# A change to a kernel

A Trainium2 kernel in Tile. Each change is traced through the code before it is run; then its result is given, and at the end why.

## The inputs

From the reference program:

~~~python
D_MODEL = 1024
BATCH = 1
SEQ = 256
DEPTH = 1
N_HEADS_ATTN = 8
HEAD_DIM = 64
ATTN_WIDTH = N_HEADS_ATTN * HEAD_DIM
MOBA_BLOCK = 256
MOBA_TOPK = 3
Q_CHUNK = 32
ROPE_THETA = 500000.0
ROT_DIM = HEAD_DIM // 4
CONV_WIDTH = 512
CONV_K = 3
N_BRANCH = 2
IN_COLS = 3 * ATTN_WIDTH + 3 * CONV_WIDTH + N_BRANCH * D_MODEL
N_GROUPS = 4
EXPERTS_PER_GROUP = 8
N_EXPERTS = N_GROUPS * EXPERTS_PER_GROUP
TOPK_IN_GROUP = 2
D_EXPERT = 512
MOE_BLOCK = 128
N_MOD = 6
EPS = 1e-6
PLE_DIM = 256
HG_HEADS = 4
HG_DK = 128
HG_DV = 128
HG_KW = HG_HEADS * HG_DK
HG_VW = HG_HEADS * HG_DV
HG_CHUNK = 64
FOX_HEADS = 8
FOX_DH = 64
FOX_W = FOX_HEADS * FOX_DH
FOX_BLOCK = 128
D_FF = ((-(-8 * D_MODEL // 3) + 255) // 256) * 256
OFF_HG_Q = 0
OFF_HG_F = OFF_HG_Q + HG_KW
OFF_HG_I = OFF_HG_F + HG_KW
OFF_HG_G = OFF_HG_I + HG_VW
OFF_FOX_Q = OFF_HG_G + HG_VW
OFF_FOX_K = OFF_FOX_Q + FOX_W
OFF_FOX_V = OFF_FOX_K + FOX_W
OFF_FOX_F = OFF_FOX_V + FOX_W
OFF_GATE = OFF_FOX_F + FOX_HEADS
def setup_inputs(seed=0):
    out = dict(first_inputs(seed))
    for name, value in second_inputs(seed + 1).items():
        if name != "x":
            out[name + "_2"] = value
    return out
def setup_inputs(seed=0):
    import zlib
    import numpy as np
    out = dict(_drawn_inputs(seed))
    spreads = {}
    factors = {'g_norm1': 4.88,
     'g_norm2': 12.185,
     'g_q': 38.724,
     'g_k': 33.949,
     'conv_b': 37.905,
     'b_rg': 200.0,
     'b_re': 64.0,
     'norm_mix_g_2': 5.412,
     'hg_lb_logits_2': 8.0,
     'hg_onorm_g_2': 31.927,
     'fox_q_norm_g_2': 168.137,
     'fox_k_norm_g_2': 184.277,
     'norm_ffn_g_2': 23.02,
     'norm_ple_g_2': 200.0,
     'p_2': 10.075,
     'w_ple_gate_2': 21.269,
     'w_ple_proj_2': 10.056,
     'fox_f_bias_2': 7.11}
    for name, (base, spread) in spreads.items():
        noise = np.random.default_rng([zlib.crc32(name.encode()), seed]).standard_normal(out[name].shape)
        drawn = base * np.exp(spread * noise) if base else spread * noise
        out[name] = __import__('jax').numpy.asarray(drawn.astype(out[name].dtype))
    for name, factor in factors.items():
        out[name] = (out[name] * factor).astype(out[name].dtype)
    return out
~~~

## The kernel

This version passes the check below. Parts that the changes do not touch are left out, as marked.

~~~python
from contextlib import ExitStack
import numpy as np
import concourse.bass as bass
import concourse.tile as tile
from concourse import mybir
F32 = mybir.dt.float32
F32R = mybir.dt.float32r
BF16 = mybir.dt.bfloat16
I32 = mybir.dt.int32
AF = mybir.ActivationFunctionType
OP = mybir.AluOpType
AX = mybir.AxisListType
PSUM = bass.MemoryType.PSUM
P = 128
T = 256
D = 1024
NE = 32
CAP = 64
EPS = 1e-6
NEG = -1.0e30
D_FF = 2816
RAW, SPL = 7, 4
RING_KINDS = ["w"] * 4 + ["r"] * RAW + ["s"] * SPL + ["w"] * 2
PLE_AT = 1, 1
RING = len(RING_KINDS)
LN_EXP = "natural_log_exp_and_others"
TABLES = {AF.Ln: LN_EXP, AF.Exp: LN_EXP, AF.Abs: LN_EXP, AF.Sigmoid: "sigmoid_and_others",
          AF.Silu: "silu_and_others"}
INPUTS = [
    "x", "c", "w_ada", "b_ada", "g_norm1", "g_norm2", "w_in", "g_q", "g_k", "conv_w", "conv_b",
    "w_pa", "w_pb", "w_o", "w_rg", "b_rg", "w_re", "b_re", "w1", "w3", "w2", "p_2",
    "norm_mix_g_2", "w_in_2", "hg_lb_logits_2", "hg_onorm_g_2", "fox_f_bias_2",
    "fox_q_norm_g_2", "fox_k_norm_g_2", "w_branch_a_2", "w_branch_b_2", "w_out_2",
    "norm_ffn_g_2", "w_ffn_gate_2", "w_ffn_up_2", "w_ffn_down_2", "norm_ple_g_2",
    "w_ple_gate_2", "w_ple_proj_2",
]
def shape_constants():
    parts, at = [], {}
    def put(name, a):
        a = np.asarray(a, np.float32).reshape(P, -1)
        at[name] = (sum(q.shape[1] for q in parts), a.shape[1])
        parts.append(a)
    i = np.arange(P)
    put("ident", np.eye(P))
    put("every32", (i % 32 == 0).astype(np.float32))
    put("causal", np.where(i[None, :] <= i[:, None], 0.0, NEG))
    put("before", (i[:, None] < i[None, :]).astype(np.float32))
    pos = np.arange(T, dtype=np.float32)
    inv = (np.float32(500000.0) ** (-np.arange(0, 16, 2, dtype=np.float32) / np.float32(16)))
    ang = (pos[:, None] * inv[None, :].astype(np.float32)).astype(np.float32)
    cos, sin = np.cos(ang).reshape(2, P, 8), np.sin(ang).reshape(2, P, 8)
# ... lines 52 to 62 left out
    put("levels", np.tile(lv, (4, 1, 1)))
# ... lines 64 to 68 left out
CONSTS, CONST_AT = shape_constants()
FIRST = sum(CONST_AT["every32"])
class Kernel:
    def __init__(self, ctx, tc, A, out, dbg=None, stop=None):
        self.tc, self.nc, self.A, self.out = tc, tc.nc, A, out
        self.scratch = tc.nc.dram_tensor("scratch", (NE, P, 4), F32, kind="Internal").ap()
        self.dbg = dbg or {}
        self.stop = stop
        pool = lambda name, bufs, **k: ctx.enter_context(tc.tile_pool(name=name, bufs=bufs, **k))
# ... lines 78 to 89 left out
    def raw(self):
        return self.raw_p.tile([P, 2048], F32, tag="raw", name="raw")
    def work(self, name="w", dt=F32):
        return self.wk.tile([P, 1024], dt, tag="wk", name=name)
    def spare(self, name):
        return self.wk.tile([P, 1024], F32, tag="xs", name=name, bufs=2)
    def half(self, name, dt=F32, n=512):
        return self.hf.tile([P, n], dt, tag="hf", name=name)
    def mm(self, dt=F32):
        return self.ps_mm.tile([P, 512], dt, tag="mm", name="mm")
    def pa(self):
        return self.ps_a.tile([P, 512], F32, tag="pa", name="pa")
    def at(self):
        return self.ps_b.tile([P, 512], F32, tag="pb", name="pb")
    def act(self, out, in_, func, **kw):
        nc, tc = self.nc, self.tc
        kept = mybir.DependencyInfo(mybir.DependencyClass.NoSync, mybir.DependencyReason.DATA)
        if TABLES[func] != self.tables:
            self.tables = TABLES[func]
            load = nc.scalar.preload_act_table_set(self.tables)
            if self.last_act is not None:
                tc.add_manual_dep(load.ins, self.last_act, kept, reason="order of activation tables")
            self.last_act = load.ins.name
        i = nc.scalar.activation(out=out, in_=in_, func=func, **kw)
        if self.last_act is not None:
            tc.add_manual_dep(i.ins, self.last_act, kept, reason="order of activation tables")
        self.last_act = i.ins.name
    def small(self, shape, name, bufs=None, dt=F32):
        return self.sm.tile(shape, dt, tag=name, name=name, **({"bufs": bufs} if bufs else {}))
    def c(self, name):
        o, n = CONST_AT[name]
        return self.cst[:, o:o + n]
    def dump(self, name, ap, dst=None):
        if name in self.dbg:
            self.nc.sync.dma_start(dst(self.dbg[name]) if dst else self.dbg[name], ap)
    def load_cols(self, W, c0, nk, ncol):
        return self.load_rows(W, 0, nk, c0, ncol)
    def load_rows(self, W, k0, nk, c0, ncol, ahead=False):
        key = (W.tensor.name, W.offset, k0, nk, c0, ncol)
        if key in self.loaded:
            return self.loaded.pop(key)
        r = self.raw()
        v = r[:, :nk * ncol].rearrange("p (k c) -> p k c", k=nk)
        self.nc.sync.dma_start(
            v, W[k0 * P:(k0 + nk) * P, c0:c0 + ncol].rearrange("(k p) c -> p k c", p=P))
        if ahead:
            self.loaded[key] = v
        return v
    def split_w(self, v):
        nc = self.nc
        a, b = v.shape[1], v.shape[2]
        hi = self.spl_p.tile([P, a, b], F32R, tag="hi", name="hi")
        lo = self.spl_p.tile([P, a, b], F32R, tag="lo", name="lo")
        nc.scalar.activation(out=hi, in_=v, func=AF.Copy)
        nc.vector.tensor_tensor(out=lo, in0=v, in1=hi.bitcast(F32), op=OP.subtract)
        return hi, lo
    def split_x(self, src, hi, lo):
        nc = self.nc
        nc.scalar.activation(out=hi, in_=src, func=AF.Copy)
        nc.vector.tensor_tensor(out=lo, in0=src, in1=hi.bitcast(F32), op=OP.subtract)
    def mm3(self, out, l, r, first, last, skip=False):
        nc = self.nc
        (lh, ll), (rh, rl) = l, r
        kw = {"skip_group_check": True} if skip else {}
        nc.tensor.matmul(out, lh, rh, start=first, stop=False, **kw)
        nc.tensor.matmul(out, lh, rl, start=False, stop=False, **kw)
        nc.tensor.matmul(out, ll, rh, start=False, stop=last, **kw)
    def stat(self, W, cols, xT, nk, consume):
        wide = 2048 // nk
        for c0 in range(cols[0], cols[1], wide):
            v = self.load_cols(W, c0, nk, min(wide, cols[1] - c0))
            for o in range(0, v.shape[2], 256):
                j = (c0 + o - cols[0]) // 256
                yield from self.stat_unit(v[:, :, o:o + 256], xT, nk, lambda ps: consume(j, ps))
    def stat_unit(self, v, xT, nk, consume):
        sub = 1024 // nk
        ps = self.mm()
        parts = {}
        for h in range(2):
            c = h * 128 // sub
            if c not in parts:
                parts[c] = self.split_w(v[:, :, c * sub:(c + 1) * sub])
            hi, lo = parts[c]
            o = (h * 128) % sub
            for k in range(nk):
                self.mm3(ps[:, h * 256:(h + 1) * 256], (hi[:, k, o:o + 128], lo[:, k, o:o + 128]), xT(k),
                         k == 0, k == nk - 1)
            if h == 1:
                consume(ps)
            yield
    def moving(self, W, c0, xT, nk, consume, split=()):
        split = list(split)
        ps = [self.mm(), self.mm()]
        for k0 in range(0, nk, 4):
            v = None if split else self.load_rows(W, k0, 4, c0, 512)
            last = k0 + 4 == nk
            parts = [self.split_w(v[:, s:s + 2, :]) for s in (0, 2)] if last else None
            order = [(t, s) for t in range(2) for s in (0, 2)] if last else [(t, s) for s in (0, 2) for t in range(2)]
            for i, (t, s) in enumerate(order):
                if not last and t == 0:
                    hi, lo = split.pop(0) if v is None else self.split_w(v[:, s:s + 2, :])
                elif last:
                    hi, lo = parts[s // 2]
# ... lines 193 to 199 left out
                if i % 2:
                    yield
    @staticmethod
    def weave(main, side, pace=1.0):
        due = 0.0
        for _ in main:
            due += pace
            while due >= 1.0:
                next(side, None)
                due -= 1.0
        for _ in side:
            pass
    @staticmethod
    def run_all(*gens):
        for g in gens:
            for _ in g:
                pass
# ... lines 217 to 229 left out
    def square_sum(self, ss, t, h, x=None):
        sq = self.half("sq")
        self.nc.scalar.activation(out=sq, in_=(x or self.xres)[t][:, h * 512:(h + 1) * 512], func=AF.Square,
                                  accum_out=ss[:, t, h:h + 1])
    def row_rstd(self, ss):
        s = self.small([P, 2], "rss2")
        self.nc.vector.tensor_tensor(out=s, in0=ss[:, :, 0], in1=ss[:, :, 1], op=OP.add)
        return self.rstd(s, D, [P, 2])
    def sums(self):
        return self.small([P, 2, 2], "rss")
    def operands(self, name="hT"):
        hi = [self.work(name + "h", F32R) for _ in range(2)]
        lo = [self.work(name + "l", F32R) for _ in range(2)]
        def xT(k):
            s = slice((k % 4) * 256, (k % 4) * 256 + 256)
            return hi[k // 4][:, s], lo[k // 4][:, s]
        return xT
# ... lines 247 to 262 left out
    def rstd_rows(self, r, name):
        nc = self.nc
        ps = self.at()
        for t in range(2):
            nc.tensor.matmul(ps[:, t * P:(t + 1) * P], r[:, t:t + 1].to_broadcast([P, P]), self.c("ident"),
                             start=True, stop=True)
        R = self.half(name)[:, 0:T]
        nc.scalar.activation(out=R, in_=ps[:, 0:T], func=AF.Copy)
        return R.unsqueeze(1).to_broadcast([P, 2, T])
    def first_norm(self):
# ... lines 273 to 284 left out
        for q0 in (0, 2):
            turned = []
            for q in (q0, q0 + 1):
# ... lines 288 to 293 left out
                turned.append(ps.rearrange("p (k t) -> p k t", k=2))
            yield
            for q, p3 in enumerate(turned):
                d = self.xnT[q0 // 2][:, 2 * q:2 * q + 2, :]
                if q == 0:
                    nc.vector.tensor_copy(d, p3)
                else:
                    nc.scalar.activation(out=d, in_=p3, func=AF.Copy)
            yield
    def modulate(self, ks, scale, shift, xT):
        nc = self.nc
        for k in ks:
            hi, lo = xT(k)
            x = self.xnT[k // 4][:, k % 4]
            f = self.half("hTf")[:, 0:T]
            nc.scalar.activation(out=hi, in_=x, func=AF.Identity, scale=scale[:, k:k + 1], bias=shift[:, k:k + 1])
            nc.vector.tensor_scalar(out=f, in0=x, scalar1=scale[:, k:k + 1], scalar2=shift[:, k:k + 1],
                                    op0=OP.mult, op1=OP.add)
            nc.vector.tensor_tensor(out=lo, in0=f, in1=hi.bitcast(F32), op=OP.subtract)
    def rows_of(self, name, groups, queue):
        n = sum(g[2] for g in groups)
        vec = self.const.tile([n, P], F32, name=name)
        o = 0
        for label, a, m in groups:
            a = a[0] if len(a.shape) == 3 else a
            queue.dma_start(vec[o:o + m], a.rearrange("a (k p) -> (a k) p", p=P))
            self.vat[label] = name, o, m
            o += m
        return vec
    def to_cols(self, name, vec):
        n = vec.shape[0]
        ps = self.at()
        self.nc.tensor.transpose(ps[:, :n], vec, self.c("ident")[:n, :n])
        self.cols[name] = self.const.tile([P, n], F32, name=name + "c")
        self.nc.vector.tensor_copy(self.cols[name], ps[:, :n])
    def consts(self):
        nc, A = self.nc, self.A
        self.vat, self.cols = {}, {}
        self.cin = self.const.tile([P, 8], F32, name="cin")
        nc.scalar.dma_start(self.cin, A["c"].rearrange("a (p k) -> (a p) k", k=8))
        self.cst = self.const.tile([P, CONSTS.shape[1]], F32, name="cst")
        nc.scalar.dma_start(self.cst[:, 0:FIRST], A["consts"][:, 0:FIRST])
        self.vec1 = self.rows_of("vec1", [("b1", A["b_ada"][:, 0:2048], 16), ("g_norm1", A["g_norm1"], 8)], nc.scalar)
        self.xres = [self.const.tile([P, D], F32, name=f"xres{t}") for t in range(2)]
# ... lines 338 to 340 left out
        sc = self.const.tile([P, 8], F32, name="silu_c")
        self.act(out=sc, in_=self.cin, func=AF.Silu)
        self.cb = self.const.tile([P, 8, 32], F32, name="cb")
        nc.vector.tensor_copy(self.cb, sc.unsqueeze(2).to_broadcast([P, 8, 32]))
    def consts_next(self):
        nc, A = self.nc, self.A
        self.wrt = self.const.tile([P, 8, 64], F32, name="wrt")
        nc.vector.memset(self.wrt, 0.0)
        nc.sync.dma_start(self.cst[:, FIRST:], A["consts"][:, FIRST:])
        self.gqk = self.const.tile([P, 2, 64], F32, name="gqk")
        self.gfx = self.const.tile([P, 2, 64], F32, name="gfx")
        self.gon = self.const.tile([P, 128], F32, name="gon")
        self.brt = self.const.tile([P, 36], F32, name="brt")
        self.fbias = self.const.tile([8, 1], F32, name="fbias")
        def spread(dst, name, n):
            nc.sync.dma_start(dst, A[name].to_broadcast([P, n]))
# ... lines 357 to 370 left out
    def consts_late(self):
        nc = self.nc
        tile_ = lambda name: self.const.tile([P, P], BF16, name=name)
        self.mask, self.identb, self.bef, self.one = (tile_(n) for n in ("maskb", "identb", "bef", "oneb"))
        self.to_cols("vec2", self.vec2)
        self.gn2c = self.col("g_norm2")
        self.lbs = self.lower_bound()
        nc.vector.tensor_scalar(out=self.gfx[:, 0], in0=self.gfx[:, 0], scalar1=0.125, scalar2=None, op0=OP.mult)
        nc.vector.tensor_copy(self.mask, self.c("causal"))
        nc.vector.tensor_copy(self.identb, self.c("ident"))
        nc.vector.tensor_copy(self.bef, self.c("before"))
        nc.vector.memset(self.one, 1.0)
    def col(self, name):
        tile_, o, n = self.vat[name]
        return self.cols[tile_][:, o:o + n]
    def ada_load(self, j):
        w = self.A["w_ada"][0].rearrange("(p k) c -> p k c", k=8)
        out = []
        for half in range(2):
            v = self.raw().rearrange("p (k c) -> p k c", k=4)
            self.nc.sync.dma_start(v, w[:, 4 * half:4 * half + 4, 512 * j:512 * j + 512])
            out.append(v)
        return out
    def ada_product(self, v):
        nc = self.nc
        ps = self.pa()
        for half in range(2):
            for g in range(4):
                nc.tensor.matmul(ps[32 * g:32 * g + 32], self.cb[:, 4 * half + g, :], v[half][:, g, :],
                                 start=half == 0, stop=half == 1, tile_position=(0, 32 * g))
            yield
        row = self.half("adarow")
        nc.vector.tensor_copy(row, ps)
        self.ada_row = row
    def ada_cols(self, j, row, cols):
        nc = self.nc
        ps = self.at()
        for m in range(4):
            nc.tensor.matmul(ps[:, m:m + 1], row[:, m * P:(m + 1) * P], self.c("every32"), start=True, stop=True)
        o = 4 * (j % 6)
        nc.vector.tensor_tensor(out=cols[:, 4 * (j % 2):4 * (j % 2) + 4], in0=ps[:, 0:4],
                                in1=self.col("b1" if j < 4 else "b2")[:, o:o + 4], op=OP.add)
    def ada(self, j, cols=None, rows=None):
        nc = self.nc
        if rows is not None:
            b = self.half("brow")
            nc.gpsimd.dma_start(b, self.A["b_ada"][:, 512 * j:512 * j + 512].to_broadcast([P, 512]))
        self.run_all(self.ada_product(self.ada_load(j)))
        if cols is not None:
            self.ada_cols(j, self.ada_row, cols)
        else:
            ps = self.at()
            nc.tensor.matmul(ps, self.c("every32").to_broadcast([P, P]), self.ada_row, start=True, stop=True)
            nc.vector.tensor_tensor(out=rows[:, 512 * (j % 2):512 * (j % 2) + 512], in0=ps, in1=b, op=OP.add)
    def head_norm(self, ps, gain, dst, rms=None):
        nc = self.nc
        sq = self.half("hsq")
        nc.scalar.activation(out=sq, in_=ps, func=AF.Square, **({} if rms is None else {"scale": rms}))
        ss = self.small([P, 8], "hss")
        nc.vector.tensor_reduce(out=ss, in_=sq.rearrange("p (h d) -> p h d", h=8), axis=AX.X, op=OP.add)
# ... lines 431 to 450 left out
    def att_prep(self, qk, crow=None):
# ... lines 452 to 457 left out
        if crow is None:
            kT = self.work("kT").rearrange("p (h t) -> p h t", h=4)
            key = lambda h: kT[:, h // 2, :]
        else:
            kz = [self.work("kz").rearrange("p (h t) -> p h t", h=4) for _ in range(2)]
            for i, z in enumerate(kz):
# ... lines 464 to 471 left out
        def put(dst, p4, s, z):
            nc.vector.tensor_copy(dst[0:64, 0:4:2, s], p4[0:64, 2 * z:2 * z + 2])
            nc.scalar.activation(out=dst[64:128, 1:4:2, s], in_=p4[64:128, 2 * z:2 * z + 2], func=AF.Copy)
        for t in range(2):
            s = slice(t * P, (t + 1) * P)
            for half in range(2):
# ... lines 478 to 485 left out
                elif crow is None:
                    nc.vector.tensor_copy(kT[:, :, s], p4)
                else:
                    for z in range(2):
                        put(kz[z], p4, s, z)
                yield
    def attention(self, qk, vt, crow=None, ccol=None):
        nc = self.nc
        ident = self.c("ident")
        yield from self.att_prep(qk, crow)
        qz, key = self.att_q, self.att_key
        mx, nb, sm, rs = (self.small([P, 2, 8], n, 2) for n in ("a_mx", "a_nb", "a_sm", "a_rs"))
        units = [(0, range(0, 4)), (0, range(4, 8))] + [(1, range(2 * i, 2 * i + 2)) for i in range(4)]
        def scores(i):
            t, hs = units[i]
            L = P * (t + 1)
            ps = self.pa()
            pv = ps.rearrange("p (h s) -> p h s", h=len(hs))
            for i, h in enumerate(hs):
                o = pv[:, i, :]
                nc.tensor.matmul(o, qz[h // 4][:, h % 4, t * P:(t + 1) * P], key(h)[:, 0:L], start=True, stop=True)
                nc.tensor.matmul(o[:, L - P:L], self.identb, self.mask, start=False, stop=True,
                                 skip_group_check=True)
            return pv
        def softmax(i, pv):
            t, hs = units[i]
            n = len(hs)
            L = P * (t + 1)
            hsl = slice(hs[0], hs[0] + n)
            nc.vector.tensor_reduce(out=mx[:, t, hsl], in_=pv, axis=AX.X, op=OP.max)
            if ccol is None:
                nc.vector.tensor_scalar(out=nb[:, t, hsl], in0=mx[:, t, hsl], scalar1=-0.125, scalar2=None,
                                        op0=OP.mult)
                scale = 0.125
            else:
                cc = ccol[:, t, hsl]
                nc.vector.tensor_tensor(out=mx[:, t, hsl], in0=mx[:, t, hsl], in1=cc, op=OP.add)
# ... lines 523 to 533 left out
        def turn(pr):
            ps = self.at()
            pt = self.half("a_pt")
            for b in range(4):
                nc.tensor.transpose(ps[:, b * P:(b + 1) * P], pr[:, b * P:(b + 1) * P], ident)
            nc.scalar.activation(out=pt, in_=ps, func=AF.Copy)
            return pt
# ... lines 541 to 543 left out
            ps = self.at()
            o = ps[:, 0:n * 64].rearrange("p (j t) -> p j t", j=n // 2)
            for i, h in enumerate(hs):
                e = 64 * (h % 2)
                for k in range(t + 1):
                    c = i * P * (t + 1) + k * P
                    nc.tensor.matmul(o[e:e + 64, i // 2, :], vt[:, k, 64 * h:64 * h + 64], pt[:, c:c + P],
                                     start=k == 0, stop=k == t)
            s = slice(t * P, (t + 1) * P)
            j = hs[0] // 2
            self.split_x(o, self.att_hi[:, j:j + n // 2, s], self.att_lo[:, j:j + n // 2, s])
        sc = scores(0)
        yield
        for i in range(6):
            nx = scores(i + 1) if i < 5 else None
            pr = softmax(i, sc)
            yield
            pt = turn(pr)
            yield
            values(i, pt)
            yield
            sc = nx
    def att_new(self):
        hi = self.work("ath", F32R).rearrange("p (k t) -> p k t", k=4)
        lo = self.work("atl", F32R).rearrange("p (k t) -> p k t", k=4)
        self.att_hi, self.att_lo = hi, lo
        return lambda k: (hi[:, k, :], lo[:, k, :])
    def merge(self, gate, Wa, ya, Wb, yb):
        nc = self.nc
        mh = [self.work("mh", F32R) for _ in range(2)]
        ml = [self.work("ml", F32R) for _ in range(2)]
        wa = wb = None
        for j in range(4):
            sig = [gate(br, j) for br in range(2)]
            if j % 2 == 0:
                wa = self.load_cols(Wa, j * 256, 4, 512)
                wb = self.load_cols(Wb, j * 256, 4, 512)
            o = (j % 2) * 256
            for w, y, s in ((wb, yb, sig[1]), (wa, ya, sig[0])):
                def cons(ps):
                    nc.vector.tensor_tensor(out=s, in0=ps, in1=s, op=OP.mult)
                self.run_all(self.stat_unit(w[:, :, o:o + 256], y, 4, cons))
            nc.vector.tensor_tensor(out=sig[0], in0=sig[0], in1=sig[1], op=OP.add)
            d = slice((j % 2) * 512, (j % 2) * 512 + 512)
            self.split_x(sig[0], mh[j // 2][:, d], ml[j // 2][:, d])
        def xT(k):
            s = slice((k % 4) * 256, (k % 4) * 256 + 256)
            return mh[k // 4][:, s], ml[k // 4][:, s]
        return xT
    def start(self, w_in, sc1, sh1, hT, proj):
        nc = self.nc
        w = {2: self.ada_load(2), 0: self.ada_load(0)}
        v = [self.load_rows(w_in, 0, 4, 512 * i, 512) for i in range(2)]
        for j in (3, 1):
            w[j] = self.ada_load(j)
        for i in range(2):
            self.load_rows(w_in, 4, 4, 512 * i, 512, ahead=True)
        def scale(h, row):
            k = slice(4 * h, 4 * h + 4)
            self.ada_cols(2 + h, row, sc1)
            nc.vector.scalar_tensor_tensor(out=sc1[:, k], in0=sc1[:, k], scalar=1.0, in1=self.col("g_norm1")[:, k],
                                           op0=OP.add, op1=OP.mult)
        self.to_cols("vec1", self.vec1)
        norm = self.first_norm()
        self.run_all(self.ada_product(w[2]))
        scale(0, self.ada_row)
        a = self.ada_product(w[0])
        next(a)
        next(norm)
        next(norm)
        self.run_all(a)
        q = proj(0, [self.split_w(v[0][:, s:s + 2]) for s in (0, 2)])
        self.ada_cols(0, self.ada_row, sh1)
        next(norm)
        self.modulate((0, 1), sc1, sh1, hT)
        next(q)
        self.modulate((2, 3), sc1, sh1, hT)
        next(q)
        next(norm)
        k = proj(1, [self.split_w(v[1][:, s:s + 2]) for s in (0, 2)])
        a, b = self.ada_product(w[3]), self.ada_product(w[1])
        self.run_all(a)
        row = self.ada_row
        self.run_all(b)
        scale(1, row)
        self.ada_cols(1, self.ada_row, sh1)
        self.modulate((4, 5, 6, 7), sc1, sh1, hT)
        for _ in range(2):
            next(k)
        return q, k
    def block1(self):
        nc, A = self.nc, self.A
        w_in = A["w_in"][0]
        col = lambda n: self.const.tile([P, 8], F32, name=n)
# ... lines 638 to 647 left out
        self.consts_late()
        self.run_all(*proj)
        self.run_all(self.moving(w_in, 1024, hT, 8,
                                 lambda t, ps: nc.scalar.activation(out=vt[:, t], in_=ps, func=AF.Copy)))
        for t in range(2):
            self.rope(t, qk[t])
            self.dump("qk1", qk[t], lambda d: d[t])
        ya = self.att_new()
        ybh = self.work("ybh", F32R)
        ybl = self.work("ybl", F32R)
        cv = {}
        def conv(j, ps):
            i, m = divmod(j, 2)
            if i == 0:
                cv["x", m] = self.half("cx")
                nc.scalar.activation(out=cv["x", m], in_=ps, func=AF.Copy)
            elif i == 1:
                u = self.half("cu", n=516).rearrange("p (j t) -> p j t", j=2)
                nc.vector.memset(u[:, :, 0:2], 0.0)
                nc.vector.tensor_tensor(out=u[:, :, 2:258], in0=ps.rearrange("p (j t) -> p j t", j=2),
                                        in1=cv["x", m].rearrange("p (j t) -> p j t", j=2), op=OP.mult)
                y = self.half("cy")
                for jj in range(2):
                    k = 2 * m + jj
                    s = slice(jj * 256, jj * 256 + 256)
                    w = [self.col("conv_w")[:, 4 * q + k:4 * q + k + 1] for q in range(3)]
                    nc.vector.tensor_scalar(out=y[:, s], in0=u[:, jj, 0:256], scalar1=w[0], scalar2=None, op0=OP.mult)
                    for q in (1, 2):
                        nc.vector.scalar_tensor_tensor(out=y[:, s], in0=u[:, jj, q:q + 256], scalar=w[q],
                                                       in1=y[:, s], op0=OP.mult, op1=OP.add)
                cv["y", m] = y
            else:
                y = cv["y", m]
                for jj in range(2):
                    k = 2 * m + jj
                    s = slice(jj * 256, jj * 256 + 256)
                    nc.vector.scalar_tensor_tensor(out=y[:, s], in0=y[:, s],
                                                   scalar=self.col("conv_b")[:, k:k + 1], in1=ps[:, s],
                                                   op0=OP.add, op1=OP.mult)
                d = slice(m * 512, m * 512 + 512)
                self.split_x(y, ybh[:, d], ybl[:, d])
        yb = lambda k: (ybh[:, k * 256:(k + 1) * 256], ybl[:, k * 256:(k + 1) * 256])
        row = {n: self.work(n) for n in ("ga1", "ga2")}
        self.ga2 = row["ga2"]
        conv_at = [(0, 0), (1, 2), (2, 1)]
        ada = [(4, dict(rows=row["ga1"])), (5, dict(rows=row["ga1"])), (6, dict(cols=self.sh2c)),
               (7, dict(cols=self.sh2c)), (8, dict(cols=self.sc2c)), (9, dict(cols=self.sc2c)),
               (10, dict(rows=row["ga2"])), (11, dict(rows=row["ga2"]))]
        def main():
            n = 0
            for i, b in conv_at:
                for j in range(2):
                    c0 = 1536 + 512 * b + 256 * j
                    yield from self.stat(w_in, (c0, c0 + 256), hT, 8, lambda _, ps: conv(2 * i + j, ps))
                    if (i, j) == PLE_AT:
                        yield from self.ple_proj()
                    for jj, kw in ada[n:n + (2 if n >= 4 else 1)]:
                        self.ada(jj, **kw)
                        n += 1
                        yield
        self.weave(main(), self.attention(qk, vt), 1.2)
        self.router_weights()
        def gate(br, j):
            v = self.load_cols(w_in, 3072 + br * D + j * 256, 8, 256)
            s = self.half("sig")
            self.run_all(self.stat_unit(v, hT, 8, lambda ps: self.act(out=s, in_=ps, func=AF.Sigmoid)))
            return s
        mT = self.merge(gate, A["w_pa"][0], ya, A["w_pb"][0], yb)
        ga1 = row["ga1"]
        ss = self.sums()
        self.x1 = [self.work("x1") for _ in range(2)]
        x1T = [self.spare("x1T") for _ in range(2)]
        for h in range(2):
            for k0 in (0, 4):
                self.load_rows(A["w_o"][0], k0, 4, 512 * h, 512, ahead=True)
        self.fetch_experts(4)
        for h in range(2):
            s = slice(h * 512, h * 512 + 512)
            def fin(t, ps):
                tmp = self.half("res")
                nc.vector.tensor_tensor(out=tmp, in0=ps, in1=ga1[:, s], op=OP.mult)
                x1 = self.x1[t]
                nc.vector.tensor_tensor(out=x1[:, s], in0=self.xres[t][:, s], in1=tmp, op=OP.add)
                ps = self.at()
                for j in range(4):
                    nc.tensor.transpose(ps[:, j * P:(j + 1) * P], x1[:, h * 512 + j * P:h * 512 + (j + 1) * P],
                                        self.c("ident"))
                self.square_sum(ss, t, h, self.x1)
                d = x1T[h].rearrange("p (j t) -> p j t", j=4)[:, :, t * P:(t + 1) * P]
                nc.vector.tensor_copy(d, ps.rearrange("p (j t) -> p j t", j=4))
                nc.gpsimd.tensor_copy(self.xres[t][:, s], x1[:, s])
            self.run_all(self.moving(A["w_o"][0], 512 * h, mT, 8, fin))
        for t in range(2):
            self.dump("x1", self.x1[t], lambda d: d[t])
        self.rstd2 = self.const.tile([P, 2], F32, name="rstd2")
        nc.vector.tensor_copy(self.rstd2, self.row_rstd(ss))
        self.router(x1T, self.rstd2)
    def router_weights(self):
        nc = self.nc
        self.g2c = g = self.const.tile([P, 8], F32, name="g2c")
        nc.vector.scalar_tensor_tensor(out=g, in0=self.sc2c, scalar=1.0, in1=self.gn2c, op0=OP.add,
                                       op1=OP.mult)
        ps = self.at()
        for k in range(8):
            nc.tensor.matmul(ps[:, 0:36], self.sh2c[:, k:k + 1].to_broadcast([P, P]), self.wrt[:, k, 0:36], start=k == 0,
                             stop=k == 7)
        nc.vector.tensor_tensor(out=self.brt, in0=ps[:, 0:36], in1=self.brt, op=OP.add)
        nc.vector.tensor_tensor(out=self.wrt, in0=self.wrt, in1=g.unsqueeze(2).to_broadcast([P, 8, 64]), op=OP.mult)
    def router(self, x1T, r):
# ... lines 757 to 765 left out
        self.lg = self.const.tile([P, 2, 36], F32, name="lg")
# ... lines 767 to 771 left out
    def routing(self):
# ... lines 773 to 775 left out
        t_ = lambda name, shape, dt=F32: self.const.tile(shape, dt, name=name)
        B = lambda a, n: a.unsqueeze(2).to_broadcast([P, 2, n])
        gl = lg[:, :, 0:4]
        def first_max(val, n, tag):
            m = t_("m" + tag, [P, 2])
            v.tensor_reduce(out=m, in_=val, axis=AX.X, op=OP.max)
            oh = t_("oh" + tag, [P, 2, n])
            v.tensor_tensor(out=oh, in0=val, in1=B(m, n), op=OP.is_equal)
            v.tensor_tensor(out=oh, in0=oh, in1=self.c(f"down{n}").unsqueeze(1).to_broadcast([P, 2, n]), op=OP.mult)
            f = t_("f" + tag, [P, 2])
            v.tensor_reduce(out=f, in_=oh, axis=AX.X, op=OP.max)
            v.tensor_tensor(out=oh, in0=oh, in1=B(f, n), op=OP.is_equal)
            return m, oh
# ... lines 789 to 845 left out
    def fetch_experts(self, n):
        while len(self.expert_q) < n and self.expert_next < len(self.expert_order):
# ... lines 848 to 857 left out
            for j, tag in enumerate(("hi", "lo")):
                if kind == "w":
                    v = self.work("ew").rearrange("p (k c) -> p k c", k=2)
                else:
                    v = self.spl_p.tile([P, 2, 512], F32, tag=tag, name=tag)
# ... lines 863 to 865 left out
    def expert_tile(self):
        v = self.expert_q.pop(0)
        self.fetch_experts(RING)
        return v
    def plan_experts(self):
        A = self.A
        self.expert_q, self.expert_order, self.expert_next = [], [], 0
        for e in range(0, NE, 2):
            for W, k0, c0 in ((A["w1"], 0, 0), (A["w1"], 4, 0), (A["w3"], 0, 0), (A["w3"], 4, 0), (A["w2"], 0, 0),
                              (A["w2"], 0, 512)):
                for i in range(2):
                    self.expert_order.append((W[0][e + i, k0 * P:(k0 + 4) * P], c0))
    def gather(self, E, X):
        nc = self.nc
        for k0 in (0, 4):
            ps = self.pa() if k0 else self.at()
            for k in range(k0, k0 + 4):
                o = ps[:, (k - k0) * P:(k - k0 + 1) * P]
                for t in range(2):
                    nc.tensor.matmul(o, self.x1[t][:, k * P:(k + 1) * P], E[:, t], start=t == 0, stop=t == 1)
                if k % 2:
                    nc.scalar.activation(out=X(k), in_=o, func=AF.Identity, scale=self.g2c[:, k:k + 1],
                                         bias=self.sh2c[:, k:k + 1])
                else:
                    nc.vector.tensor_scalar(out=X(k), in0=o, scalar1=self.g2c[:, k:k + 1],
                                            scalar2=self.sh2c[:, k:k + 1], op0=OP.mult, op1=OP.add)
    def moe(self):
# ... lines 893 to 895 left out
        X = self.moe_in(0)
        for e in range(0, NE, 2):
# ... lines 898 to 900 left out
            E = self.half("moeE")[:, 0:T].rearrange("p (t c) -> p t c", t=2)
# ... lines 902 to 907 left out
            if e + 2 < NE:
                X = self.moe_in(e + 2)
            self.moe_down(hid, ET, ws)
    def moe_in(self, e):
        Er = self.half("moeEr")[:, 0:T].rearrange("p (t c) -> p t c", t=2)
        for t in range(2):
            for i in range(2):
                self.nc.vector.tensor_scalar(out=Er[:, t, i * CAP:(i + 1) * CAP], in0=self.c("iota")[:, 0:CAP],
                                             scalar1=self.slot[:, t, e + i:e + i + 1], scalar2=self.rstd2[:, t:t + 1],
                                             op0=OP.is_equal, op1=OP.mult)
        X = self.spare("moeX").rearrange("p (k c) -> p k c", k=8)
        self.gather(Er, lambda k: X[:, k])
        return X
    def moe_back(self, e, E):
# ... lines 922 to 927 left out
        ET = self.half("moeET", F32R)[:, 0:T]
# ... lines 929 to 970 left out
    def scatter(self, ET, yh, yl, sl):
        nc = self.nc
        for t in range(2):
            ps = self.pa()
            nc.tensor.matmul(ps, ET[:, t * P:(t + 1) * P], yh, start=True, stop=False)
            nc.tensor.matmul(ps, ET[:, t * P:(t + 1) * P], yl, start=False, stop=True)
            nc.vector.tensor_tensor(out=self.xres[t][:, sl], in0=self.xres[t][:, sl], in1=ps, op=OP.add)
    def moe_overflow(self):
        nc, tc = self.nc, self.tc
        cnt = nc.values_load(self.maxcnt[0:1, 0:1], min_val=0, max_val=T)
        with tc.If(cnt > CAP):
            sw = self.half("ov_sw")[:, 0:4 * NE].rearrange("p (e j) -> p e j", j=4)
            for t in range(2):
                nc.vector.tensor_copy(sw[:, :, t], self.slot[:, t])
                nc.vector.tensor_copy(sw[:, :, 2 + t], self.We[:, t])
            nc.sync.dma_start(self.scratch.rearrange("e p j -> p e j"), sw)
            with tc.For_i(0, NE, 1) as e:
                self.overflow_expert(e)
    def overflow_expert(self, e):
        nc, A = self.nc, self.A
        col = self.small([P, 4], "ov_col")
        nc.sync.dma_start(col, self.scratch[bass.ds(e, 1)].rearrange("a p j -> p (a j)"))
        def piece(W, k, c0):
            v = self.half("ov_w")
            nc.sync.dma_start(v, W[bass.ds(e, 1), k * P:(k + 1) * P, c0:c0 + 512].rearrange("a p c -> p (a c)"))
            return v
        for off in (CAP, CAP + P):
# ... lines 998 to 1005 left out
            X = [self.half("ov_X").rearrange("p (k j) -> p k j", k=4) for _ in range(2)]
# ... lines 1007 to 1010 left out
            ET = self.half("ov_ET", F32R)
# ... lines 1012 to 1044 left out
    def block2(self):
        nc, A = self.nc, self.A
# ... lines 1047 to 1053 left out
        r = self.const.tile([P, 2], F32, name="rstd3")
        nc.vector.tensor_copy(r, self.row_rstd(ss))
        R = self.rstd_rows(r, "rrow")
# ... lines 1057 to 1059 left out
        def eat_q(j, ps):
            s = slice(j * 512, j * 512 + 512)
            a = self.half("hgq_")
            nc.vector.tensor_tensor(out=three(a), in0=three(ps), in1=R, op=OP.mult)
            self.act(out=qs[:, s], in_=a, func=AF.Sigmoid)
            nc.vector.tensor_tensor(out=qs[:, s], in0=a, in1=qs[:, s], op=OP.mult)
        def eat_f(j, ps):
            s = slice(j * 512, j * 512 + 512)
            nc.vector.tensor_tensor(out=three(fs[:, s]), in0=three(ps), in1=R, op=OP.mult)
            self.act(out=fs[:, s], in_=fs[:, s], func=AF.Sigmoid)
        self.run_all(self.stat(w, (512, 1024), hT, 8, eat_f), self.stat(w, (0, 512), hT, 8, eat_q))
        qk = [self.work("fqk") for _ in range(2)]
        vt = self.work("fvt").rearrange("p (t c) -> p t c", t=2)
        hg = {}
        def fox_in():
            for i in range(2):
                yield from self.moving(w, 2048 + 512 * i, hT, 8, lambda t, ps: self.head_norm(
                    ps, self.gfx[:, i], qk[t][:, 512 * i:512 * i + 512], r[:, t:t + 1]))
            hg["c"] = self.fox_decay(w, hT, R)
            yield from self.moving(w, 3072, hT, 8, lambda t, ps: nc.scalar.activation(
                out=vt[:, t], in_=ps, func=AF.Copy, scale=r[:, t:t + 1]))
        self.weave(fox_in(), self.hgrn_scores(qs, fs, self.lbs, hg), 1.0)
# ... lines 1082 to 1084 left out
        crow, ccol = hg["c"]
        yb = self.att_new()
        ya = {}
        def rest_in():
            for c0, d in ((1024, vi), (1536, sg)):
                yield from self.moving(w, c0, hT, 8, lambda t, ps: nc.scalar.activation(
                    out=d[:, t], in_=ps, func=AF.Copy, scale=r[:, t:t + 1]))
            for br in range(2):
                for j in range(4):
                    g = gates[2 * br + j // 2][:, (j % 2) * 512:(j % 2) * 512 + 512]
                    c0 = 3592 + br * D + j * 256
                    yield from self.stat(w, (c0, c0 + 256), hT, 8,
                                         lambda _, ps: nc.vector.tensor_tensor(out=three(g), in0=three(ps), in1=R,
                                                                               op=OP.mult))
        def chains():
            att = self.attention(qk, vt, crow, ccol)
            for _ in range(12):
                next(att)
                yield
            o = yield from self.hgrn_out(hg, vi, sg)
            yield from att
            yield from self.hgrn_gate(o, sg, ya)
        self.weave(rest_in(), chains(), 1.25)
        for g in gates:
            self.act(out=g, in_=g, func=AF.Sigmoid)
        mT = self.merge(lambda br, j: gates[2 * br + j // 2][:, (j % 2) * 512:(j % 2) * 512 + 512],
                        A["w_branch_a_2"][0], ya["x"], A["w_branch_b_2"][0], yb)
        hT = self.operands("fT")
        ss = self.sums()
        self.residual(A["w_out_2"][0], mT, hT, ss)
        for t in range(2):
            self.dump("x3", self.xres[t], lambda d: d[t])
        hT, r = self.ffn(hT, self.row_rstd(ss))
        for h in range(2):
            s = slice(h * 512, h * 512 + 512)
            def fin(t, ps):
                g = self.half("res")
                self.act(out=g, in_=ps, func=AF.Sigmoid, scale=r[:, t:t + 1])
                nc.vector.tensor_tensor(out=g, in0=g, in1=self.proj[t][:, s], op=OP.mult)
                nc.vector.tensor_tensor(out=g, in0=g, in1=self.xres[t][:, s], op=OP.add)
                nc.sync.dma_start(self.out[0, t * P:(t + 1) * P, s], g)
            self.run_all(self.moving(A["w_ple_gate_2"][0], 512 * h, hT, 8, fin))
    def residual(self, W, xT, hT, ss):
        nc = self.nc
        for h in range(2):
            s = slice(h * 512, h * 512 + 512)
            def fin(t, ps):
                nc.vector.tensor_tensor(out=self.xres[t][:, s], in0=self.xres[t][:, s], in1=ps, op=OP.add)
                if t == 1:
                    self.turned(hT, h, self.col("norm_ffn_g_2"))
                self.square_sum(ss, t, h)
            self.run_all(self.moving(W, 512 * h, xT, 8, fin))
    def lower_bound(self):
        nc = self.nc
        l = self.col("hg_lb_logits_2").rearrange("p (a h) -> p a h", a=2)
        m = self.const.tile([P, 4], F32, name="lbm")
        nc.vector.tensor_tensor(out=m, in0=l[:, 0], in1=l[:, 1], op=OP.max)
        e = self.const.tile([P, 2, 4], F32, name="lbe")
# ... lines 1143 to 1147 left out
        lb = self.const.tile([P, 2, 4], F32, name="lb")
# ... lines 1149 to 1151 left out
    def hgrn_scores(self, qs, fs, lb, out):
# ... lines 1153 to 1167 left out
        self.dump("b", b)
        yield
        qp = [self.work("qp") for i in range(2)]
        kp = [self.work("kp") for i in range(2)]
# ... lines 1172 to 1174 left out
        S = [self.pa() for _ in range(2)]
# ... lines 1176 to 1180 left out
        ST = [self.work("ST") for _ in range(2)]
        acc = self.half("hgacc")[:, 0:256].rearrange("p (g t) -> p g t", g=8)
        def diag(l, kk, qq):
            d = self.at()
            for h in range(4):
                self.hg_diag(d, h, kk, qq)
            d = d[:, 0:256].rearrange("p (g t) -> p g t", t=32)
            mask = lv[:, l].unsqueeze(1).to_broadcast([P, 8, 32])
            if l == 0:
                v.tensor_tensor(out=acc, in0=d, in1=mask, op=OP.mult)
            else:
                tmp = self.half("hgtmp")[:, 0:256].rearrange("p (g t) -> p g t", g=8)
                v.tensor_tensor(out=tmp, in0=d, in1=mask, op=OP.mult)
                nc.gpsimd.tensor_tensor(out=acc, in0=acc, in1=tmp, op=OP.add)
        sd = [ST[0][:, 0:512], ST[0][:, 512:1024]]
        s01 = ST[1][:, 0:512]
        for li, m in enumerate((128, 64, 32, 16, 8, 4, 2, 1)):
# ... lines 1198 to 1207 left out
            nc.gpsimd.tensor_tensor(out=kv[:, :, 0, :], in0=kv[:, :, 0, :], in1=view(kf)[:, :, 0, :], op=OP.mult)
            yield
            if m == 128:
                S01 = self.at()
# ... lines 1212 to 1229 left out
        diag(5, kf, qs)
        yield
        for i in range(2):
            for r in range(4):
# ... lines 1234 to 1236 left out
    def hgrn_out(self, hg, vi, sg):
# ... lines 1238 to 1241 left out
        for t in range(2):
# ... lines 1243 to 1259 left out
            o_.append(o)
            yield
        return o_
    def hgrn_gate(self, o_, sg, out):
# ... lines 1264 to 1267 left out
        for t in range(2):
# ... lines 1269 to 1276 left out
            self.split_x(ps.rearrange("p (h t) -> p h t", h=4), hh[:, :, t * P:(t + 1) * P], hl[:, :, t * P:(t + 1) * P])
            yield
        out["x"] = lambda k: (hh[:, k, :], hl[:, k, :])
    def hg_diag(self, d, h, kk, qq):
        for i in range(2):
            for r in range(4):
                c = h * 256 + i * P + r * 32
                self.nc.tensor.matmul(d[32 * r:32 * r + 32, (i * 4 + h) * 32:(i * 4 + h) * 32 + 32], kk[:, c:c + 32],
                                      qq[:, c:c + 32], start=True, stop=True, skip_group_check=True,
                                      tile_position=(0, 32 * r))
    def fox_decay(self, w, hT, R):
# ... lines 1288 to 1312 left out
        ccol = self.const.tile([P, 2, 8], F32, name="fox_cc")
# ... lines 1314 to 1319 left out
    def ple_proj(self):
        nc, A = self.nc, self.A
        p = self.half("p_in").rearrange("p (t d) -> p t d", t=2)
        nc.gpsimd.dma_start(p, A["p_2"][0, 0].rearrange("(t p) d -> p t d", p=P))
        ps = self.at()
        for k in range(2):
            for t in range(2):
                nc.tensor.transpose(ps[:, k * 256 + t * P:k * 256 + (t + 1) * P], p[:, t, k * P:(k + 1) * P],
                                    self.c("ident"))
        ph, pl = self.half("p_h", F32R), self.half("p_l", F32R)
        self.split_x(ps, ph, pl)
        self.proj = [self.const.tile([P, D], F32, name=f"proj{t}") for t in range(2)]
        v = self.load_rows(A["w_ple_proj_2"][0], 0, 2, 0, D)
        w = [self.split_w(v[:, k:k + 1]) for k in range(2)]
        for t in range(2):
            for h in range(2):
                hs = slice(h * 512, h * 512 + 512)
                ps = self.mm()
                for k in range(2):
                    s = slice(k * 256 + t * P, k * 256 + (t + 1) * P)
                    self.mm3(ps, (ph[:, s], pl[:, s]), (w[k][0][:, 0, hs], w[k][1][:, 0, hs]), k == 0, k == 1)
                nc.scalar.activation(out=self.proj[t][:, hs], in_=ps, func=AF.Copy)
            yield
    def ffn(self, hT, r):
        nc, A = self.nc, self.A
        R = self.rstd_rows(r, "rrow")
# ... lines 1346 to 1349 left out
        for j in range(nj + 1):
            if j < nj:
                ps = []
                for w in (wg, wu):
                    v = self.load_cols(w, j * 256, 8, 256)
                    self.run_all(self.stat_unit(v, hT, 8, ps.append))
                g = self.half("ffg")
                nc.vector.tensor_tensor(out=g.rearrange("p (j t) -> p j t", j=2),
# ... lines 1358 to 1405 left out
def build(tc, A, out, dbg=None, stop=None):
    with ExitStack() as ctx:
        Kernel(ctx, tc, A, out, dbg, stop).run()
def kernel(**inputs):
# ... lines 1410 to 1414 left out
    A = {n: nc.dram_tensor(n, a.shape, mybir.dt.from_np(a.dtype), kind="ExternalInput").ap()
         for n, a in arrays.items()}
    out = nc.dram_tensor("out", (1, T, D), F32, kind="ExternalOutput").ap()
# ... lines 1418 to 1422 left out
~~~

## The check

Each version is built for the chip and then run in the instruction-level simulator with its race detector on. The run must end, and the outputs must be finite and agree with the reference within bounds. A version can fail by a data race, a semaphore race, a deadlock, NaN or inf, wrong values, a read of memory that it has not written, or a refusal by the build. The simulator fills memory that was never written with NaN and refuses most reads of bytes that still belong to an earlier tile. Tile gives a tile its slot at its first write; tiles of one tag take their slots in the order in which the code first writes them, while other ready work may be reordered; a deadlock over slots is found when the kernel is built. The race detector takes semaphore waits and drains, with what follows from them, as order. Queue order serves between TensorE's matmuls and transposes, except in the row-tile case below; on another engine it does not order a compute instruction's write after an earlier compute instruction's read, whatever the distance. It also counts as data races, when nothing orders them, two engines on one PSUM bank and 32-partition quadrant, reads included; two matmuls from different row tiles of one tiling mode into one bank and quadrant; and two Pool instructions in which different Q7 cores both read or both write the same 16 partitions, the cores being counted from each operand's start partition. A wait on an engine's compute instruction covers its earlier compute instructions. Most reads of SBUF or PSUM bytes last written under another tensor's name are refused, padding included.

## Change 1, to the kernel above

~~~diff
--- before.py
+++ after.py
@@ -21,7 +21,8 @@
 D_FF = 2816
 RAW, SPL = 7, 4
 RING_KINDS = ["w"] * 4 + ["r"] * RAW + ["s"] * SPL + ["w"] * 2
-PLE_AT = 1, 1
+PLE_AT = 2, 1
+ADA_AT = (0, 1), (1, 0), (1, 1), (2, 0)
 RING = len(RING_KINDS)
 LN_EXP = "natural_log_exp_and_others"
 TABLES = {AF.Ln: LN_EXP, AF.Exp: LN_EXP, AF.Abs: LN_EXP, AF.Sigmoid: "sigmoid_and_others",
@@ -568,7 +569,7 @@
         lo = self.work("atl", F32R).rearrange("p (k t) -> p k t", k=4)
         self.att_hi, self.att_lo = hi, lo
         return lambda k: (hi[:, k, :], lo[:, k, :])
-    def merge(self, gate, Wa, ya, Wb, yb):
+    def merge(self, gate, Wa, ya, Wb, yb, side=iter(())):
         nc = self.nc
         mh = [self.work("mh", F32R) for _ in range(2)]
         ml = [self.work("ml", F32R) for _ in range(2)]
@@ -583,6 +584,7 @@
                 def cons(ps):
                     nc.vector.tensor_tensor(out=s, in0=ps, in1=s, op=OP.mult)
                 self.run_all(self.stat_unit(w[:, :, o:o + 256], y, 4, cons))
+                next(side, None)
             nc.vector.tensor_tensor(out=sig[0], in0=sig[0], in1=sig[1], op=OP.add)
             d = slice((j % 2) * 512, (j % 2) * 512 + 512)
             self.split_x(sig[0], mh[j // 2][:, d], ml[j // 2][:, d])
@@ -693,26 +695,30 @@
         ada = [(4, dict(rows=row["ga1"])), (5, dict(rows=row["ga1"])), (6, dict(cols=self.sh2c)),
                (7, dict(cols=self.sh2c)), (8, dict(cols=self.sc2c)), (9, dict(cols=self.sc2c)),
                (10, dict(rows=row["ga2"])), (11, dict(rows=row["ga2"]))]
+        def more():
+            for jj, kw in ada:
+                self.ada(jj, **kw)
+                yield
+        more = more()
         def main():
-            n = 0
             for i, b in conv_at:
                 for j in range(2):
                     c0 = 1536 + 512 * b + 256 * j
                     yield from self.stat(w_in, (c0, c0 + 256), hT, 8, lambda _, ps: conv(2 * i + j, ps))
                     if (i, j) == PLE_AT:
                         yield from self.ple_proj()
-                    for jj, kw in ada[n:n + (2 if n >= 4 else 1)]:
-                        self.ada(jj, **kw)
-                        n += 1
+                    if (i, j) in ADA_AT:
+                        next(more)
                         yield
         self.weave(main(), self.attention(qk, vt), 1.2)
-        self.router_weights()
         def gate(br, j):
             v = self.load_cols(w_in, 3072 + br * D + j * 256, 8, 256)
             s = self.half("sig")
             self.run_all(self.stat_unit(v, hT, 8, lambda ps: self.act(out=s, in_=ps, func=AF.Sigmoid)))
             return s
-        mT = self.merge(gate, A["w_pa"][0], ya, A["w_pb"][0], yb)
+        mT = self.merge(gate, A["w_pa"][0], ya, A["w_pb"][0], yb, more)
+        self.run_all(more)
+        self.router_weights()
         ga1 = row["ga1"]
         ss = self.sums()
         self.x1 = [self.work("x1") for _ in range(2)]
~~~

### Trace

1. Hunks in order.
 - Constants: `PLE_AT` moves to `2, 1`; `ADA_AT` names four (i, j) pairs.
 - `merge` takes `side=iter(())`.
 - `next(side, None)` follows each `stat_unit` of the inner loop. It can issue an `ada`: two "raw" tiles, one "pa" bank, one "pb" bank, one or two "hf" tiles.
 - `block1`: generator `more` replaces the counter `n`, `main` advances it four times, `more` is passed to `merge` and drained, and `router_weights` moves behind that.

2. Are all eight products still issued once, in order? `conv_at` is `[(0, 0), (1, 2), (2, 1)]`, so (i, j) runs (0,0), (0,1), (1,0), (1,1), (2,0), (2,1).
 - Before, the slice gave jj 4, 5, 6, 7 on the first four trips, then 8 and 9, then 10 and 11.
 - Now (0,0) issues none; (0,1) issues 4; (1,0) issues 5; (1,1) issues 6; (2,0) issues 7; (2,1) issues none.
 - A generator body runs up to its `yield`, so each `next` traces exactly one `self.ada`.
 - In `merge`, j=0 issues 8 after the wb unit and 9 after the wa unit; j=1 issues 10 and 11; j=2 and j=3 get `None`.
 - `self.run_all(more)` finds nothing left. All eight are issued.

3. Python scoping. `more = more()` rebinds a local; the generator body never names `more`. `main` reads it as a closure after the rebinding. The bare `next(more)` in `main` runs four times against eight items, so no StopIteration escapes. The default `iter(())` is shared between calls but is always empty, so `block2`'s `merge` is unchanged.

4. Is `sc2c` complete before its reader? jj 8 fills columns 0:4 and jj 9 fills 4:8 through `cols[:, 4 * (j % 2):4 * (j % 2) + 4]`. `router_weights` reads all of `self.sc2c` and `self.sh2c`, and it now stands after `merge` and `self.run_all(more)`. In its old place it would have read unwritten columns; the move closes that. Its outputs `g2c`, `wrt` and `brt` serve `router` and `gather`, both later; the printed lines of `merge`, `gate` and `stat_unit` touch none of them. `router` itself is partly left out, but its call stands at the end of `block1`.

5. `ga1` and `ga2`. jj 4 and 5 write the halves of `ga1` inside the weave; `fin` reads `ga1` after `merge`. jj 10 and 11 write `ga2[:, 0:512]` and `[:, 512:1024]`; the tile is kept in `self.ga2` for later readers. Tile gives a slot at first write, so `ga2` takes its "wk" slot at j=1 of `merge` instead of inside the weave. `mh[0]` and `ml[0]` are now written before it, `mh[1]` and `ml[1]` after it, at j=2. Does this raise the count of live "wk" tiles? The set at the end of `merge` is the same, and earlier it is one smaller. No new tile exists, so the peak does not rise.

6. "raw" slots, `RAW` = 7. At j=0 the order is gate v, gate v, wa, wb, then two for jj 8 and two for jj 9; at j=1 gate v, gate v, two for jj 10, two for jj 11; at j=2 the next gates and a new wa, wb.
 - wa and wb stay held over j=0 and j=1, leaving five slots.
 - The gate tiles are freed by their `split_w`, which does not wait on any ada.
 - jj 8 and 9 need four of the five. Each pair is freed when its matmuls have run, and these need `cb` and a "pa" bank only.
 - At j=1 the gates take freed slots. Could they need the slot of wa, whose last read comes later? Slots come from a free pool, so any freed one serves. No cycle of waits arises with two long holders.
 - `load_rows(..., ahead=True)` for `w_o` comes after `merge`, so `self.loaded` adds no holder here.

7. "hf" slots; the pool's count is in the left-out `__init__`. In `merge` sig[0] and sig[1] are live, plus `adarow` and, for jj 10 and 11, `brow`: four at the worst per trip, if each is freed before the next starts.
 - `adarow` ends with the `every32` matmuls; `brow` ends at the add into `rows`. Neither reads a sig tile, so tiles in this order can likely drain.
 - The weave already held as many: at the old (0,1), with jj 5, cx 0 and cx 1 plus `brow` and `adarow` were live, beside attention's tiles. At the new (1,0), jj 5 has cx 1 and cy 0 plus the same two.
 - `ple_proj` keeps `p_h` and `p_l` over a yield. At (1,1) cy 0 and cy 1 were also live; at (2,1) both have been consumed by `split_x`. Pressure falls there.

8. PSUM. `ada_product` takes a "pa" tile and `ada_cols` a "pb" tile, while `stat_unit` holds an "mm" tile. Two live tiles do not share a bank under Tile. In `merge`, attention has finished tracing, so "pa" and "pb" face fewer users than before. The ada matmuls use positions `(0, 32 * g)`, one row tile with four column tiles in separate quadrants; the Trainium skill's PSUM page restricts different row tiles on one bank, which does not occur here. The first matmul in each quadrant has `start=half == 0`, so each quadrant's accumulation bits are cleared once and no other group opens there.

9. `self.ada_row` is a shared attribute. `ada` runs its product to the end and reads the row at once, with no yield between, so interleaving cannot swap rows. `cons` captures `s`, but the unit has run before `next(side, None)`. `main`'s lambda over i and j is consumed within its own `yield from`.

10. Weave balance. `main` had 12 stat yields, 8 ada and 2 PLE: 22. Now 12 + 4 + 2 = 18, so 1.2 × 18 gives 21 advances of attention. Attention has at least 4 + 1 + 18 = 23 (part of `att_prep` is left out); the final `for _ in side` drains the rest. So `ya` is fully traced before `merge` reads it. `proj` is written at (2,1), still before its use in `block2`.

11. Activation tables. `ada` makes no call to `self.act`; its vector copies and adds bring no table. PLE uses Copy directly, as filler that every set carries. The Sigmoid loads of the gates come after the drained attention, in traced order.

12. Operand legality. Each moved instruction keeps its engine and memories: VectorE reads "pa" and "pb", gpsimd only issues `brow`'s DMA into SBUF. Semaphores come from Tile for the moved reads and writes alike.

13. Weighing. No fault was found. The riskiest new access is `router_weights` reading `sc2c` and `sh2c` now that jj 8 and 9 are issued inside `merge`; its new place behind `merge` closes that. The remaining doubt is slot order in "hf", whose count is unseen, yet the demand per trip does not exceed what the weave already held. The forecast is a pass.

Verdict before the run: it passes the check (chance of passing: 88 in 100).

### Result

The version passed the check.

## Why change 1 passed

A near version read memory that it had not written, or went out of bounds:

~~~text
RuntimeError: Attempt to read data for sbuf tensor sc2c_101 (id: 16) accessed memory that's uninitialized
~~~

From that version to this one:

~~~diff
--- before.py
+++ after.py
@@ -22,6 +22,6 @@
 RAW, SPL = 7, 4
 RING_KINDS = ["w"] * 4 + ["r"] * RAW + ["s"] * SPL + ["w"] * 2
-PLE_AT = 0, 1
-ADA_AT = (1, 0), (2, 0)
+PLE_AT = 2, 1
+ADA_AT = (0, 1), (1, 0), (1, 1), (2, 0)
 RING = len(RING_KINDS)
 LN_EXP = "natural_log_exp_and_others"
@@ -712,5 +712,4 @@
                         yield
         self.weave(main(), self.attention(qk, vt), 1.2)
-        self.router_weights()
         def gate(br, j):
             v = self.load_cols(w_in, 3072 + br * D + j * 256, 8, 256)
~~~

The easiest break was the read of `self.sc2c` in `router_weights`. Calls 8 and 9 of `ada` fill its two halves, and the change moves both out of `main()` into `merge`: `ADA_AT` lets `main()` issue only jj 4 to 7, then `next(side, None)` issues 8 and 9 at j=0 and 10 and 11 at j=1. The version stays right because the call between `self.weave(main(), self.attention(qk, vt), 1.2)` and `gate` is removed, and the remaining one stands after `self.run_all(more)`.

The near version shows the loss. Its `ADA_AT` has two places, so only jj 4 and 5 ran before its early `self.router_weights()`. The first instruction there, with `in0=self.sc2c`, met columns that no `ada` had written, which the message names: `sc2c_101` ... uninitialized. `sh2c`, written by jj 6 and 7, was also unwritten at that call, but is read later. By the code, four places in `ADA_AT` alone would not cure it, since 8 and 9 still fall in `merge`; removing the call does (not run separately).

The deciding rule comes from the check and the message: memory must be written before a VectorE instruction reads it. Tile orders conflicting accesses as the code traces them, so a reader traced before its writer gets no data.

On a chip. No chip run of this version is shown, and a pass in the simulator leaves that open.

The trace in hindsight. The forecast was right. Step 4 decided it: it said that the old place "would have read unwritten columns", which the near run confirms for `sc2c`. Step 12 is false in "gpsimd only issues `brow`'s DMA": the moved `ple_proj` also issues `nc.gpsimd.dma_start(p, ...)`, equally legal, into SBUF. The other counts hold on recounting: 22 yields before, 18 now, 21 advances of attention, and 8 products issued. Step 7 rested on the unseen "hf" count, and step 10 partly on left-out `att_prep` lines; the pass settles the slot doubt, since a deadlock over slots is found when the kernel is built.

To carry over. When a change moves producers from one loop into a later one through a generator, count which producers have been issued at each reader's place, and see that no early call to the reader remains.
